# A change to a kernel

A Trainium2 kernel in raw Bass. Each change is traced through the code before it is run; then its result is given, and at the end why.

## The inputs

From the reference program:

~~~python
D_MODEL = 1024
BATCH = 1
SEQ = 1024
DEPTH = 1
N_ATT_HEADS = 4
QK_DIM = 64
V_DIM = 2 * QK_DIM
ATT_QK_WIDTH = N_ATT_HEADS * 2 * QK_DIM
ATT_WIDTH = N_ATT_HEADS * V_DIM
POOL_WINDOWS = (2, 4, 8, 16)
N_POOL_GROUPS = len(POOL_WINDOWS)
POOL_WIDTH = D_MODEL - ATT_WIDTH
POOL_GROUP_DIM = POOL_WIDTH // N_POOL_GROUPS
MIX_WIDTH = ATT_WIDTH + POOL_WIDTH
IN_WIDTH = 2 * ATT_QK_WIDTH + ATT_WIDTH + POOL_WIDTH
N_BUCKETS = 32
MAX_DISTANCE = 128
Q_BLOCK = 128
N_EXPERTS = 32
TOP_K = 4
D_FF = D_MODEL
SWIGLU_LIMIT = 7.0
SWIGLU_ALPHA = 1.702
EXPERT_BLOCK = 128
EPS = 1e-5
kernel_name = "hybrid_diffattn_pool_moe_encoder"
_drawn_inputs = setup_inputs
def setup_inputs(seed: int = 0) -> dict:
    key = jax.random.key(seed)
    ks = jax.random.split(key, 24)
    nrm = lambda k, shape, s: jax.random.normal(k, shape, jnp.float32) * s
    L, D, E, F = DEPTH, D_MODEL, N_EXPERTS, D_FF
    return {
        "x": nrm(ks[0], (BATCH, SEQ, D), 1.0),
        "rel_table": nrm(ks[1], (N_BUCKETS, N_ATT_HEADS), 0.5),
        "norm1": 1.0 + nrm(ks[2], (L, D), 0.05),
        "w_in": nrm(ks[3], (L, D, IN_WIDTH), D ** -0.5),
        "lambda_q1": nrm(ks[4], (L, QK_DIM), 0.1),
        "lambda_k1": nrm(ks[5], (L, QK_DIM), 0.1),
        "lambda_q2": nrm(ks[6], (L, QK_DIM), 0.1),
        "lambda_k2": nrm(ks[7], (L, QK_DIM), 0.1),
        "subln_g": 1.0 + nrm(ks[8], (L, V_DIM), 0.05),
        "w_pool": nrm(ks[9], (L, N_POOL_GROUPS, POOL_GROUP_DIM, POOL_GROUP_DIM), POOL_GROUP_DIM ** -0.5),
        "pool_scale": 1.0 + nrm(ks[10], (L, POOL_WIDTH), 0.1),
        "w_out": nrm(ks[11], (L, MIX_WIDTH, D), MIX_WIDTH ** -0.5),
        "norm2": 1.0 + nrm(ks[12], (L, D), 0.05),
        "w_router": nrm(ks[13], (L, D, E), D ** -0.5),
        "b_router": nrm(ks[14], (L, E), 0.01),
        "w_gate": nrm(ks[15], (L, E, D, F), D ** -0.5),
        "b_gate": nrm(ks[16], (L, E, F), 0.01),
        "w_up": nrm(ks[17], (L, E, D, F), D ** -0.5),
        "b_up": nrm(ks[18], (L, E, F), 0.01),
        "w_down": nrm(ks[19], (L, E, F, D), F ** -0.5),
        "b_down": nrm(ks[20], (L, E, D), 0.01),
        "final_norm": 1.0 + nrm(ks[21], (D,), 0.05),
    }
def setup_inputs(seed=0):
    import zlib
    import numpy as np
    out = dict(_drawn_inputs(seed))
    spreads = {}
    factors = {'b_router': 2.685, 'b_gate': 8.0, 'b_up': 22.55, 'b_down': 8.0}
    for name, (base, spread) in spreads.items():
        noise = np.random.default_rng([zlib.crc32(name.encode()), seed]).standard_normal(out[name].shape)
        drawn = base * np.exp(spread * noise) if base else spread * noise
        out[name] = __import__('jax').numpy.asarray(drawn.astype(out[name].dtype))
    for name, factor in factors.items():
        out[name] = (out[name] * factor).astype(out[name].dtype)
    return out
~~~

## The kernel

This version passes the check below. Parts that the changes do not touch are left out, as marked.

~~~python
import math
from contextlib import ExitStack
import concourse.bass as bass
from concourse import mybir
F32 = mybir.dt.float32
BF16 = mybir.dt.bfloat16
I32 = mybir.dt.int32
U32 = mybir.dt.uint32
ALU = mybir.AluOpType
ACT = mybir.ActivationFunctionType
AX_X = mybir.AxisListType.X
P = 128
SEQ = 1024
D = 1024
TT = SEQ // P
DT = D // P
HALF = 512
HEADS = 4
QK = 64
# ... lines 20 to 23 left out
BIAS_W = 1920
EXPERTS = 32
TOP_K = 4
CHUNK = 128
MAX_ITEMS = SEQ * TOP_K // CHUNK + EXPERTS
BLK = 256
UNIT = 4
KINDS = 3
TABLE = MAX_ITEMS + 3
ROW_SET = 8
ROW_SETS = EXPERTS // ROW_SET
# ... lines 35 to 41 left out
def encoder_kernel(nc, t, out):
    with ExitStack() as ctx:
        def sb(name, cols, dt=F32):
            return ctx.enter_context(nc.sbuf_tensor(name, [P, cols], dt))
        def sem(name):
            return ctx.enter_context(nc.semaphore(name))
# ... lines 48 to 50 left out
        X = sb("x", 8192)
        Z = sb("work", 19552)
        PS = ctx.enter_context(nc.psum_tensor("psum", [P, 8 * HALF], F32))
# ... lines 54 to 59 stand in the diff
        neglam = sb("neglam", 1)
        halfneg = sb("halfneg", UNIT)
# ... lines 62 to 97 left out
        prob = Z[:, 12352:12352 + SETS * 2048].rearrange("p (s m n) -> p s m n", s=SETS, m=2)
        aT = Z[:, 18528:19552].rearrange("p (k n) -> p k n", k=TT)
# ... lines 100 to 106 stand in the diff
        pick = Z[:, 6400:7424].rearrange("p (i k e) -> p i k e", i=TT, k=TOP_K)
        after = Z[:, 8448:8512].bitcast(BF16)
        ones = Z[:, 8512:8576].bitcast(BF16)
        onesf = Z[:, 8576:8704]
        diag = Z[:, 8704:8704 + 4 * TABLE]
# ... lines 112 to 117 left out
        parts_e = parts.rearrange("p (e i c) -> p e i c", e=EXPERTS, i=TT)
        parts_i = parts.rearrange("p (e i c) -> p i e c", e=EXPERTS, i=TT)
        taken = [9000]
        def small(cols):
            taken[0] += cols
            assert taken[0] <= 12288
            return Z[:, taken[0] - cols:taken[0]]
# ... lines 125 to 128 left out
        mask = small(128).bitcast(BF16).rearrange("p (i e) -> p i e", i=TT)
        over = small(7 * EXPERTS).rearrange("p (e c) -> p e c", e=EXPERTS)
        gate = small(32).rearrange("p (i k) -> p i k", i=TT)
        b_r, cnt, nit, endi, shift, onese, is_exp, ejunk, iota_e = (small(EXPERTS) for _ in range(9))
        gsum, ginv, iota_p, iota_t, missing, limits = (small(c) for c in (8, 8, 1, 1, 1, 7))
        of_p, ofc, less = (small(c) for c in (4, 1, 1))
        iota_c = small(CHUNK)
# ... lines 136 to 155 stand in the diff
        last_of, first = bounds[:, 0:TABLE], bounds[:, 2 * TABLE:]
        total = small(2)[0:1, :].bitcast(I32)
# ... lines 158 to 186 left out
        brep_d = nc.dram_tensor("bias_rows_repeated", [HEADS, P, 2048], F32)
# ... lines 188 to 244 left out
        s_lgt = sem("router_logits_ready")
        s_small2 = sem("router_in")
# ... lines 247 to 253 stand in the diff
        s_mask = sem("mask_ready")
        s_rank = sem("rank_psum")
        s_gex = sem("gate_shift_ready")
        s_ge = sem("gate_exp_ready")
# ... lines 258 to 267 stand in the diff
        s_accin = sem("residual_stored")
        s_found = sem("places_ready")
        s_dest = sem("dest_ready")
        s_gates = sem("gates_ready")
        s_parts = sem("parts_ready")
# ... lines 273 to 276 left out
        s_xtp = sem("rows_psum")
        s_xT = sem("xT_ready")
# ... lines 279 to 308 left out
        s_ldve = sem("last_item_step")
# ... lines 310 to 321 left out
        def proj_out(n):
            half, c = divmod(n, 16)
            cols = slice(half * HALF, (half + 1) * HALF)
# ... lines 325 to 335 left out
        def _(sp):
# ... lines 337 to 344 left out
            for dst, src in ((reltab, t["rel_table"]), (onehot, t["onehot"]),
                             (edge[:, :], t["edges"].partition_broadcast(P))):
                sp.dma_start(dst, src).then_inc(s_small, 16)
# ... lines 348 to 355 left out
            for h in range(HEADS):
                sp.wait_ge(s_proj, N_PROJ // 2 + 4 if h < 2 else N_PROJ)
                src = bass.AP(brep_d, h * P * 2048 + P - 1, [[2047, P], [1, BIAS_W]])
# ... lines 359 to 366 stand in the diff
            for n, name in enumerate(("b_gate", "b_up", "b_down")):
                sp.dma_start(brows[:, n * D:(n + 1) * D], t[name][0]).then_inc(s_brow, 16)
            wgu_d = [t[name][0].rearrange("e (k p) n -> p e k n", p=P) for name in ("w_gate", "w_up")]
            wdn_d = t["w_down"][0].rearrange("e (k p) n -> p e k n", p=P)
            def load_gu(m, half, e):
                ks = slice(4 * half, 4 * half + 4)
                src = wgu_d[m][:, e, ks, :]
                if len(src.shape) == 4:
                    src = src.rearrange("p e k n -> p (e k) n")
                sp.dma_start(wgu[:, m, ks, :], src).then_inc(s_wk[half], 16)
            def load_dn(half, e):
                ks = slice(4 * half, 4 * half + 4)
                src = wdn_d[:, e, ks, :]
                if len(src.shape) == 4:
                    src = src.rearrange("p e k n -> p (e k) n")
                sp.dma_start(wdn[:, ks, :], src).then_inc(s_wk[2 + half], 16)
            def bias_rows(b):
                for part in range(3):
                    to = slice(32 * b + part, 32 * b + part + 3 * ROW_SET - 2, 3)
                    dst = brow_sets[to, :].rearrange("p (s n) -> p s n", s=ROW_SETS)
                    for m in range(2):
                        sp.dma_start(dst[:, :, m * BLK:(m + 1) * BLK], bsrc[part, b, :, :, m, :]).then_inc(s_browin, 16)
                    sp.dma_start(dst[:, :, HALF:], dsrc[part, b % 2]).then_inc(s_browin, 16)
# ... lines 390 to 414 left out
            n_items = sp.value_load(total[0:1, 0:1], min_val=EXPERTS, max_val=MAX_ITEMS)
# ... lines 416 to 431 left out
            kind = sp.value_load(items[0:1, bass.ds(n_items + (2 * TABLE - 1), 1)], min_val=0, max_val=KINDS - 1)
# ... lines 433 to 442 left out
        def _(pl):
            step = [0]
            def link(ins):
                step[0] += 1
                ins.then_inc(s_pl, 1)
                pl.wait_ge(s_pl, step[0])
# ... lines 449 to 464 left out
            for g in range(GROUPS):
                src = pT[:, g, :]
                lo, hi = 1, SEQ + 2 * PAD
                for r in range(g + 1):
                    dst = win[:, r % 2, :]
# ... lines 470 to 474 left out
                    src = dst
# ... lines 476 to 516 left out
            def gate_parts(i):
# ... lines 518 to 526 left out
                pl.tensor_copy(parts_i[:, i, :, 5], rest).then_inc(s_parts, 1)
                pl.wait_ge(s_parts, i + 1)
# ... lines 529 to 546 left out
            n_items = pl.value_load(total[0:1, 0:1], min_val=EXPERTS, max_val=MAX_ITEMS)
            with pl.Fori(0, MAX_ITEMS) as j:
                with pl.If(j < n_items - 1):
                    gather_rows(j + 2)
                    pl.wait_ge(s_yr, UNIT * j + 2 * UNIT)
                    pl.sem_inc(s_begin, 1)
                    for b in range(UNIT):
                        pl.indirect_dma_start(acc_d[:, :], bass.IndirectOffsetOnAxis(dest[:, b:b + 1], 0),
                                              yrow[:, b * BLK:(b + 1) * BLK], None,
                                              compute_op=ALU.add).then_inc(s_yst[b], 16)
                    for b in range(UNIT):
                        pl.wait_ge(s_yst[b], 16 * j + 16)
                    pl.sem_inc(s_added, 1)
            pl.wait_ge(s_xg, n_items * 16 + 16)
# ... lines 561 to 567 stand in the diff
                                      bass.IndirectOffsetOnAxis(dest[:, b:b + 1], 0)).then_inc(s_ylast, 16)
            for lo, hi in ((0, 2), (2, 4), (4, 8)):
                pl.wait_ge(s_fss, hi)
                link(pl.tensor_scalar(fms[:, lo:hi], fsum[:, lo:hi], 1.0 / D, EPS, ALU.mult, ALU.add))
# ... lines 572 to 583 left out
        def _(act):
            for dst, src in ((grows[0:8, :], t["norm1"][0].rearrange("(a n) -> a n", n=P)),
# ... lines 586 to 588 left out
                act.dma_start(dst, src).then_inc(s_grows, 16)
# ... lines 590 to 594 left out
            for n in range(0, N_PROJ, 2):
# ... lines 596 to 607 left out
                dst, scale = proj_out(n)
# ... lines 609 to 693 left out
            def move_xT(n, q):
                act.wait_ge(s_xtp, 2 * n + (q + 1))
                act.activation(xT[:, 4 * q:4 * q + 4, :].rearrange("p k c -> p (k c)"), bank(7),
                               ACT.Copy).then_inc(s_xT, 1)
            def choose(e, of_set):
                act.activation(brow, brow_sets[:, of_set], ACT.Copy, scale=of_place[:, e]).then_inc(s_chosen, 1)
# ... lines 700 to 704 left out
            n_items = act.value_load(total[0:1, 0:1], min_val=EXPERTS, max_val=MAX_ITEMS)
            act.sem_inc(s_yr, UNIT)
            act.sem_inc(s_added, 1)
            act.sem_inc(s_aTm, 1)
            def sigmoid(j, b):
                act.wait_ge(s_gu, UNIT * j + b + 1)
                act.activation(sig[:, b, :], bank(b, BLK), ACT.Sigmoid, scale=ALPHA).then_inc(s_sig, 1)
# ... lines 712 to 720 left out
            with act.Fori(0, MAX_ITEMS) as j:
                with act.If(j < n_items - 1):
# ... lines 723 to 731 left out
                    move_xT(j + 1, 1)
# ... lines 733 to 739 stand in the diff
                                       scale=dgate[:, b:b + 1]).then_inc(s_yr, 1)
            last = act.value_load(total[0:1, 1:2], min_val=EXPERTS - 1, max_val=MAX_ITEMS - 1)
            move_xT(n_items, 0)
# ... lines 743 to 747 left out
            act.wait_ge(s_k03, n_items)
# ... lines 749 to 764 left out
        def _(dve):
            step = [0]
            def link(ins):
                step[0] += 1
                ins.then_inc(s_dve, 1)
                dve.wait_ge(s_dve, step[0])
# ... lines 771 to 773 left out
            dve.tensor_scalar(subg[:, :], gains[:, 20:21], 1.0 - LAM_INIT, None, ALU.mult).then_inc(s_gains, 1)
# ... lines 775 to 801 left out
            def proj_moves(half):
                for n in range(half * 16 + 1, half * 16 + 16, 2):
                    dve.wait_ge(s_proj, n + 1)
                    dst, scale = proj_out(n)
# ... lines 806 to 823 left out
            def logits(u, m):
# ... lines 825 to 835 left out
                at = (TT - 1 - i) * P
# ... lines 837 to 859 left out
            def residual(i):
                for q in range(2):
                    n = 2 * i + q
                    dve.wait_ge(s_y1, n + 1)
                    part = xv[:, i, q * HALF:(q + 1) * HALF]
# ... lines 865 to 867 left out
            def norm_rows(i):
# ... lines 869 to 874 left out
                dve.scalar_tensor_tensor(xn[:, i % 2, :], xv[:, i, :], rstd[:, i:i + 1], gain2, ALU.mult,
                                         ALU.mult).then_inc(s_xn, 1)
            def top_k(i):
                dve.wait_ge(s_rsum, i + 1)
                dve.tensor_tensor(logit[:, i, :], bank(6 + i % 2, EXPERTS, P), b_r, ALU.add).then_inc(s_lgt, 1)
# ... lines 880 to 885 left out
                with nc.allow_low_precision(reason="sums of one 1 at most"):
                    dve.tensor_reduce(mask[:, i, :], pick[:, i, :, :].rearrange("p k e -> p e k"), AX_X,
                                      ALU.add).then_inc(s_mask, 1)
                dve.tensor_scalar(gate[:, i, :], top[:, i, 0:TOP_K], top[:, i, 0:1], None,
                                  ALU.subtract).then_inc(s_gex, 1)
            def finish_gates(i):
                dve.wait_ge(s_ge, i + 1)
                link(dve.reciprocal(ginv[:, i:i + 1], gsum[:, i:i + 1]))
                dve.tensor_scalar(gate[:, i, :], gate[:, i, :], ginv[:, i:i + 1], None, ALU.mult).then_inc(s_gates, 1)
            def split_bias(n):
                src, cols = brows[:, n * D:(n + 1) * D], slice(n * D, (n + 1) * D)
# ... lines 897 to 900 left out
                dve.tensor_copy(biasp[0:EXPERTS, cols], src).then_inc(s_split, 1)
                dve.wait_ge(s_split, 5 * n + 1)
                dve.tensor_tensor(brest, src, biasp[0:EXPERTS, cols], ALU.subtract).then_inc(s_split, 1)
                dve.wait_ge(s_split, 5 * n + 2)
                dve.tensor_copy(bmid, brest).then_inc(s_split, 1)
                dve.tensor_copy(biasp[EXPERTS:2 * EXPERTS, cols], brest).then_inc(s_split, 1)
# ... lines 907 to 909 left out
                last = dve.tensor_copy(biasp[2 * EXPERTS:3 * EXPERTS, cols], brest)
                if n == 2:
# ... lines 912 to 919 stand in the diff
                if i < TT:
# ... lines 921 to 930 left out
            dve.scalar_tensor_tensor(slot[:, :, :], bank(5, TT * EXPERTS).rearrange("p (i e) -> p i e", i=TT), 1.0,
                                     mask[:, :, :], ALU.add, ALU.mult).then_inc(s_slot, 1)
# ... lines 933 to 935 left out
            def item_slots(chain, e, n):
                own = slot[:, :, e].rearrange("p i e -> p (i e)")
                chain(dve.scalar_tensor_tensor(col, own, last_of[:, n], own, ALU.is_le, ALU.mult))
                chain(dve.tensor_scalar(col, col, first[:, n], None, ALU.subtract))
# ... lines 940 to 975 stand in the diff
            link(dve.tensor_scalar(nit, nit, 1.0, None, ALU.add))
            link(dve.tensor_tensor_scan(endi, onese, nit, 0.0, ALU.mult, ALU.add))
            link(dve.scalar_tensor_tensor(shift, endi, -float(CHUNK), cnt, ALU.mult, ALU.add))
            link(dve.tensor_scalar(is_exp, endi, iota_p, None, ALU.is_le))
            link(dve.tensor_reduce(of_p[:, 0:1], is_exp, AX_X, ALU.add))
# ... lines 981 to 986 left out
            link(dve.scalar_tensor_tensor(of_p[:, 2:3], of_p[:, 1:2], 97.0, less, ALU.is_lt, ALU.add))
            link(dve.tensor_scalar(of_p[:, 3:4], of_p[:, 1:2], 1.0 - CHUNK, 1.0, ALU.add, ALU.max))
            for n in range(4):
                dve.tensor_scalar(diag[:, n * TABLE:(n + 1) * TABLE], ident[:, 0:TABLE], of_p[:, n:n + 1], None,
                                  ALU.mult).then_inc(s_diag, 1)
# ... lines 992 to 1024 stand in the diff
                dve.tensor_scalar(ucl[:, b, :], bank(b, BLK, BLK), LIMIT + 1.0, 1.0 - LIMIT, ALU.min,
                                  ALU.max).then_inc(s_ucl, 1)
                dve.tensor_tensor(gact[:, b, :], bank(b, BLK), sig[:, b, :], ALU.mult).then_inc(s_sg, 1)
                dve.wait_ge(s_ucl, UNIT * j + b + 1)
                dve.wait_ge(s_sg, UNIT * j + b + 1)
                dve.scalar_tensor_tensor(hid[:, b, :], gact[:, b, :], ACT_LIMIT, ucl[:, b, :], ALU.min,
                                         ALU.mult).then_inc(s_hid, 1)
            with dve.Fori(0, MAX_ITEMS) as j:
                with dve.If(j < n_items - 1):
                    local = [0]
                    def chain(ins):
                        local[0] += 1
# ... lines 1037 to 1068 stand in the diff
            for i in range(TT):
                dve.wait_ge(s_frs, i + 1)
                dve.scalar_tensor_tensor(xv[:, i, :], xv[:, i, :], frs[:, i:i + 1], gfin, ALU.mult,
                                         ALU.mult).then_inc(s_fo, 1)
            dve.wait_ge(s_dps, n_items)
            dve.wait_ge(s_ylast, 16 * UNIT)
            for b in range(UNIT):
                dve.scalar_tensor_tensor(yrow[:, b * BLK:(b + 1) * BLK], bank(4 + b // 2, BLK, (b % 2) * BLK),
                                         dgate[:, b:b + 1], ylast[:, b * BLK:(b + 1) * BLK], ALU.mult,
                                         ALU.add).then_inc(s_fy, 1)
            dve.wait_ge(s_glast, 32)
# ... lines 1080 to 1086 stand in the diff
                dve.scalar_tensor_tensor(yrow[:, b * BLK:(b + 1) * BLK], yrow[:, b * BLK:(b + 1) * BLK], lrs[:, b:b + 1],
                                         glast[:, b * BLK:(b + 1) * BLK], ALU.mult, ALU.mult).then_inc(s_lo, 1)
        @block.tensor
        def _(pe):
# ... lines 1091 to 1156 left out
            def scores(u):
# ... lines 1158 to 1160 left out
                for c in range(2):
                    for m in range(2):
                        rows = slice(m * QK, (m + 1) * QK)
# ... lines 1164 to 1225 left out
            def router(i):
# ... lines 1227 to 1229 left out
                for r in range(2):
                    for c in range(4):
                        at = (6 + i % 2) * HALF
# ... lines 1233 to 1235 left out
            def router_sum(i):
                pe.wait_ge(s_rpart, i + 1)
# ... lines 1238 to 1244 stand in the diff
                    if i == 2:
                        xn_transposes(0)
# ... lines 1247 to 1264 left out
            pe.wait_ge(s_x1, 2 * TT)
            rank(TT - 1).then_inc(s_rank, 1)
# ... lines 1267 to 1304 stand in the diff
            second = pe.value_load(items[0:1, 1:2], min_val=0, max_val=EXPERTS - 1)
# ... lines 1306 to 1319 stand in the diff
            third_expert = pe.alloc_register("third_expert")
            pe.reg_load(next_tokens, items[0:1, TABLE:TABLE + 1])
            pe.reg_load(loaded_expert, items[0:1, 0:1])
# ... lines 1323 to 1326 left out
            def item(j, e, e2, tokens):
                def bias(b):
# ... lines 1329 to 1335 left out
                    cols = P if tokens == 128 else 64 if b < 2 else 32
# ... lines 1337 to 1340 left out
                def gate_up_32(b, ks):
                    for k in ks:
                        for c in range(4):
                            out = PS[32 * c:32 * c + 32, b * HALF:(b + 1) * HALF].rearrange("p (m n) -> p m n", m=2)[:, :, 0:P]
                            at = b * HALF + c * P
                            mm = pe.matmul(out, xT[:, k, 0:32], wgu[:, :, k, at:at + P], start=False, stop=(k == DT - 1))
                    return mm
                def gate_up(b, ks):
                    if tokens == 32:
                        return gate_up_32(b, ks)
                    lo, cols, groups = (0, P, 1) if tokens == 128 else (0, 64, 2) if b < 2 and tokens > 32 else \
# ... lines 1352 to 1365 left out
                def down_bias():
# ... lines 1367 to 1376 left out
                    if tokens in (32, 96):
                        at = 4 * HALF + (2 * BLK if tokens == 96 else 0)
# ... lines 1379 to 1405 left out
                def down_rest():
                    pe.wait_ge(s_aTm, UNIT * j + 2 + 2)
                    at = 4 * HALF + 2 * BLK
# ... lines 1409 to 1418 left out
                def down_32(b, blocks=range(4)):
                    pe.wait_ge(s_aTm, UNIT * j + b + 2)
                    pe.wait_ge(s_wk[2 + b], 16 * e + 16)
                    for c in blocks:
                        for h in range(4):
                            mm = pe.matmul(PS[32 * h:32 * h + 32, 4 * HALF:4 * HALF + BLK],
                                           actT[:, 2 * b, 32 * c:32 * c + 32],
# ... lines 1426 to 1435 stand in the diff
                pe.wait_ge(s_hid, UNIT * j + UNIT)
                if tokens == 32:
                    pe.sem_inc(s_pbegin, 1)
# ... lines 1439 to 1442 left out
                mm.then_inc(s_k03, 1)
                def rows(q):
                    if q == 0:
                        pe.wait_ge(s_xg, 16 * j + 32)
# ... lines 1447 to 1454 stand in the diff
                def hidden(b):
                    transposes(b).then_inc(s_htp, 1 if b < units - 1 else UNIT - b)
                def next_item():
                    pe.reg_load(next_tokens, items[0:1, bass.ds(j + (TABLE + 1), 1)])
                    pe.reg_load(loaded_expert, items[0:1, bass.ds(j + 1, 1)])
                    pe.reg_alu(next_expert, loaded_expert, 0, ALU.max)
                    pe.reg_load(third_expert, items[0:1, bass.ds(j + 3, 1)])
                if tokens == 32:
# ... lines 1463 to 1468 stand in the diff
                    down_32(0, range(0, 2))
# ... lines 1470 to 1472 left out
                if tokens == 64:
# ... lines 1474 to 1479 stand in the diff
                    down_64(0, 0)
# ... lines 1481 to 1483 left out
                    down_64(1, 1).then_inc(s_dps, 1)
# ... lines 1485 to 1490 stand in the diff
                    hidden(1)
                    rows(1)
# ... lines 1493 to 1498 left out
                    down_rest().then_inc(s_dps, 1)
# ... lines 1500 to 1505 stand in the diff
                    gate_up_ends(3)
                    next_item()
                    hidden(2)
                    rows(1)
# ... lines 1510 to 1520 left out
            def run_item(tokens):
                with here(f"experts_{tokens}"):
                    j = pe.snap(turn, min_val=0, max_val=MAX_ITEMS - 1)
                    e = pe.snap(next_expert, min_val=0, max_val=EXPERTS - 1)
                    e2 = pe.snap(third_expert, min_val=0, max_val=EXPERTS - 1)
# ... lines 1526 to 1547 left out
def kernel(**inputs):
# ... lines 1549 to 1558 left out
    at = np.concatenate([np.arange(8), np.arange(SEQ - 8, SEQ)])
    edges = []
    for w in (2, 4, 8, 16):
        lo, hi = np.maximum(at - w // 2, 0), np.minimum(at - w // 2 + w - 1, SEQ - 1)
        edges.append(1.0 / (hi - lo + 1))
    edges = np.concatenate(edges)[None, :].astype(np.float32)
    p, b = np.arange(P)[:, None], np.arange(UNIT)[None, :]
# ... lines 1566 to 1577 stand in the diff
    share[:, :, 0, UNIT] = EPS
# ... lines 1579 to 1594 left out
~~~

## The check

Each version is built for the chip and then run in the instruction-level simulator with its race detector on. The run must end, and the outputs must be finite and agree with the reference within bounds. A version can fail by a data race, a semaphore race, a deadlock, NaN or inf, wrong values, a read of memory that it has not written, or a refusal by the build. The simulator fills memory that was never written with NaN and refuses most reads of bytes that still belong to an earlier tile. The race detector takes semaphore waits and drains, with what follows from them, as order. Queue order serves between TensorE's matmuls and transposes, except in the row-tile case below; on another engine it does not order a compute instruction's write after an earlier compute instruction's read, whatever the distance. It also counts as data races, when nothing orders them, two engines on one PSUM bank and 32-partition quadrant, reads included; two matmuls from different row tiles of one tiling mode into one bank and quadrant; and two Pool instructions in which different Q7 cores both read or both write the same 16 partitions, the cores being counted from each operand's start partition. A wait on an engine's compute instruction covers its earlier compute instructions. Most reads of SBUF or PSUM bytes last written under another tensor's name are refused, padding included.

## Change 1, to the kernel above

~~~diff
--- before.py
+++ after.py
@@ -54,6 +54,11 @@
         xv = X[:, :].rearrange("p (t d) -> p t d", t=TT)
         def bank(b, n=HALF, at=0):
             return PS[:, b * HALF + at:b * HALF + at + n]
+        def index_out(b):
+            return bank(b, CHUNK, BLK)
+        rows_out, next_out = bank(6, 3, 400), bank(6, 1, 404)
+        second_rows_out = bank(5, 3, 400)
+        places_out = bank(6, 2 * UNIT, 408).rearrange("p (b c) -> p b c", c=2)
         ident = sb("ident", P)
         gains = sb("gains", 24)
         subg = sb("subg", 1)
@@ -100,7 +105,6 @@
         xn = Z[:, 0:2048].rearrange("p (b n) -> p b n", b=2)
         h2T = Z[:, 2048:4096].rearrange("p (b k n) -> p b k n", b=2, k=DT)
         w_r = Z[:, 4096:4352].rearrange("p (k e) -> p k e", k=DT)
-        spreadf = Z[:, 4352:5120]
         gain2 = Z[:, 5120:6144]
         junk2 = Z[:, 7424:8448]
         rparts = Z[:, 6144:6400].rearrange("p (b c) -> p b c", b=2)
@@ -136,20 +140,20 @@
         pickT = small(512).bitcast(BF16).rearrange("p (i c) -> p i c", i=TT)
         gpick = Z[:, taken[0] - 512:taken[0] - 512 + TOP_K * EXPERTS].rearrange("p (k e) -> p k e", k=TOP_K)
         pick0 = small(512).bitcast(BF16).rearrange("p (i c) -> p i c", i=TT)
-        spread = small(384).bitcast(BF16).rearrange("p (r c) -> p r c", r=6)
+        sel = small(8).bitcast(BF16)
+        parts_own = small(24).bitcast(BF16).rearrange("p (i c) -> p i c", i=TT)
         onesb = small(64).bitcast(BF16)
         col = small(8)
         idx = small(1).bitcast(U32)
-        new, empty, keep0 = small(1), small(1), small(1)
-        idxb = small(4).bitcast(BF16)
-        found = small(8).rearrange("p (a b) -> p a b", a=2)
-        lost = small(4)
-        later, nextitem = small(8), small(8)
+        new, empty = small(1), small(1)
+        parts_now, parts_next = (small(CHUNK // 2).bitcast(BF16) for _ in range(2))
+        found, lost, later = small(4), small(4), small(8)
         dest = small(4).bitcast(U32)
         dgate = small(4)
-        tables = small(24 + 2 * EXPERTS)
+        tables = small(40 + 2 * EXPERTS)
         place, away, of_row = tables[:, 0:12], tables[:, 12:24], tables[:, 24:24 + EXPERTS]
         of_place = tables[:, 24 + EXPERTS:24 + 2 * EXPERTS]
+        sel_rows = tables[:, 24 + 2 * EXPERTS:]
         items = small(3 * TABLE)[0:1, :].bitcast(I32)
         ends = small(EXPERTS)[0:1, :].bitcast(I32)
         bounds = Z[:, 17536:17536 + 3 * TABLE]
@@ -247,7 +251,7 @@
         s_gain2 = sem("second_gain_in")
         s_brow = sem("bias_in_rows")
         s_tabin = sem("tables_in")
-        s_spread = sem("spread_ready")
+        s_sel = sem("selection_ready")
         s_split = sem("bias_parts_step")
         s_biasp = sem("bias_parts_ready")
         s_c2 = sem("router_constants_ready")
@@ -258,10 +262,12 @@
         s_tab = sem("tables_ready")
         s_wk = sems("weights_in", 4)
         s_pick = sem("pick_ready")
+        s_own = sem("expert_parts_ready")
         s_ips0 = sem("first_rows_psum")
         s_ips = sem("index_psum")
         s_idxb = sem("index_parts_ready")
-        s_rps = sem("spread_psum")
+        s_gps2 = sem("next_rows_psum")
+        s_rps = sem("places_psum")
         s_idx = sem("index_ready")
         s_xg = sem("rows_gathered")
         s_begin = sem("indirect_begun")
@@ -359,8 +365,7 @@
                 sp.dma_start(bias[:, h, :], src).then_inc(s_bias[h], 16)
             sp.dma_start(w_out[:, :, :], t["w_out"][0].rearrange("(c p) n -> p c n", p=P)).then_inc(s_wout, 16)
             sp.wait_ge(s_o, UNITS)
-            sp.dma_start(tables[:, :], t["tables"][:, 0:24 + 2 * EXPERTS]).then_inc(s_tabin, 16)
-            sp.dma_start(spreadf, t["tables"][:, 24 + 2 * EXPERTS:]).then_inc(s_tabin, 16)
+            sp.dma_start(tables[:, :], t["tables"]).then_inc(s_tabin, 16)
             sp.dma_start(gain2, t["norm2"].partition_broadcast(P)).then_inc(s_gain2, 16)
             sp.dma_start(w_r[:, :, :], t["w_router"][0].rearrange("(k p) e -> p k e", p=P)).then_inc(s_small2, 16)
             sp.dma_start(b_r, t["b_router"][0:1, :].partition_broadcast(P)).then_inc(s_small2, 16)
@@ -561,7 +566,7 @@
             pl.wait_ge(s_k03, n_items)
             pl.sem_inc(s_begin, 1)
             pl.memset(lsq[:, UNIT:UNIT + 1], 1.0).then_inc(s_one, 1)
-            pl.wait_ge(s_dest, n_items + 1)
+            pl.wait_ge(s_dest, n_items)
             pl.sem_inc(s_begin, 1)
             for b in range(UNIT):
                 pl.indirect_dma_start(ylast[:, b * BLK:(b + 1) * BLK], None, acc_d[:, :],
@@ -733,7 +738,7 @@
                     move_hidden(j, 3)
                     act.wait_ge(s_biased, j + 1)
                     choose(bass.ds(follower, 1), bass.ds(follower // ROW_SET * (2 * HALF), 2 * HALF))
-                    act.wait_ge(s_dest, j + 2)
+                    act.wait_ge(s_dest, j + 1)
                     act.wait_ge(s_dps, j + 1)
                     for b in range(UNIT):
                         act.activation(yrow[:, b * BLK:(b + 1) * BLK], bank(4 + b // 2, BLK, (b % 2) * BLK), ACT.Copy,
@@ -912,8 +917,9 @@
                     last.then_inc(s_biasp, 1)
             dve.wait_ge(s_small2, 32)
             dve.wait_ge(s_c2, 10)
-            dve.wait_ge(s_tabin, 32)
-            dve.tensor_copy(spread.rearrange("p r c -> p (r c)"), spreadf).then_inc(s_spread, 1)
+            dve.wait_ge(s_tabin, 16)
+            dve.memset(index_out(6), 0.0).then_inc(s_sel, 1)
+            dve.tensor_copy(sel, sel_rows).then_inc(s_sel, 1)
             for i in range(TT + 2):
                 if 1 <= i < TT:
                     norm_rows(i - 1)
@@ -940,36 +946,29 @@
             def compare(dst=pickT):
                 dve.tensor_tensor(dst, iota_c.unsqueeze(1).to_broadcast([P, TT, CHUNK]),
                                   col.unsqueeze(2).to_broadcast([P, TT, CHUNK]), ALU.is_equal).then_inc(s_pick, 1)
+            def own_parts(e):
+                return dve.tensor_copy(parts_own.rearrange("p i c -> p (i c)"),
+                                       parts_e[:, e, :, :].rearrange("p e i c -> p (e i c)"))
             def row_numbers(chain, src):
-                chain(dve.tensor_reduce(new, src, AX_X, ALU.add))
-                chain(dve.scalar_tensor_tensor(empty, new, 1.0, missing, ALU.is_lt, ALU.mult))
-                chain(dve.scalar_tensor_tensor(new, new, -1.0, empty, ALU.add, ALU.add))
+                chain(dve.scalar_tensor_tensor(empty, src, 1.0, missing, ALU.is_lt, ALU.mult))
+                chain(dve.scalar_tensor_tensor(new, src, -1.0, empty, ALU.add, ALU.add))
                 dve.tensor_copy(idx, new).then_inc(s_idx, 1)
-            def index_parts(n):
-                src = bank(5 if isinstance(n, int) and n == 1 else 6, 6, BLK)
-                if isinstance(n, int) and n == 0:
-                    dve.tensor_scalar(idxb[:, 0:6], src, keep0, None, ALU.mult).then_inc(s_idxb, 1)
-                else:
-                    dve.tensor_copy(idxb[:, 0:6], src).then_inc(s_idxb, 1)
-                dve.wait_ge(s_idxb, n + 1)
-            def places(chain, n, kind):
-                dve.wait_ge(s_rps, n + 1)
-                src = PS[:, bass.ds(kind * 24 + (6 * HALF + BLK + 8), 24)]
-                chain(dve.tensor_reduce(found.rearrange("p a b -> p b a"),
-                                        src.rearrange("p (b a c) -> p b a c", b=UNIT, a=2), AX_X, ALU.add))
-                chain(dve.scalar_tensor_tensor(lost, found[:, 0, :], 1.0, away[:, bass.ds(kind * 4, 4)],
+            def first_row_numbers(src):
+                link(dve.tensor_reduce(new, src, AX_X, ALU.add))
+                row_numbers(link, new)
+            def places(chain, kind):
+                chain(dve.scalar_tensor_tensor(lost, places_out[:, :, 0], 1.0, away[:, bass.ds(kind * 4, 4)],
                                                ALU.is_lt, ALU.mult))
-                chain(dve.scalar_tensor_tensor(found[:, 0, :], found[:, 0, :], float(UNIT),
+                chain(dve.scalar_tensor_tensor(found, places_out[:, :, 0], float(UNIT),
                                                place[:, bass.ds(kind * 4, 4)], ALU.mult, ALU.add))
-                chain(dve.tensor_tensor(later[:, 0:4], found[:, 0, :], lost, ALU.add))
-                dve.tensor_copy(later[:, 4:8], found[:, 1, :]).then_inc(s_found, 1)
-                dve.wait_ge(s_found, n + 1)
+                dve.tensor_tensor(later[:, 0:4], found, lost, ALU.add).then_inc(s_found, 1)
+                dve.tensor_copy(later[:, 4:8], places_out[:, :, 1]).then_inc(s_found, 1)
             compare(pick0)
             finish_gates(TT - 1)
             dve.wait_ge(s_rank, 2)
             link(dve.tensor_copy(cnt, bank(4, EXPERTS)))
             dve.wait_ge(s_ips0, 1)
-            row_numbers(link, bank(6, 3, BLK))
+            first_row_numbers(rows_out)
             link(dve.tensor_tensor(over, cnt.unsqueeze(2).to_broadcast([P, EXPERTS, 7]),
                                    limits.unsqueeze(1).to_broadcast([P, EXPERTS, 7]), ALU.is_gt))
             link(dve.tensor_reduce(nit, over, AX_X, ALU.add))
@@ -992,33 +991,30 @@
             dve.tensor_copy(ends, endi[0:1, :]).then_inc(s_tab, 1)
             link(dve.tensor_copy(total[0:1, 0:1], endi[0:1, EXPERTS - 1:EXPERTS]))
             link(dve.tensor_scalar(total[0:1, 1:2], endi[0:1, EXPERTS - 1:EXPERTS], -1.0, None, ALU.add))
-            def shift_places(n):
-                dve.tensor_copy(nextitem, later).then_inc(s_dest, 1)
-                dve.wait_ge(s_dest, n + 1)
             dve.wait_ge(s_tps, 1)
             dve.tensor_copy(items, PS[0:1, 3 * HALF:3 * HALF + 3 * TABLE]).then_inc(s_tab, 1)
             dve.tensor_copy(bounds, bank(3, 3 * TABLE, TABLE)).then_inc(s_tab, 1)
             dve.wait_ge(s_tab, 3)
             dve.sem_inc(s_hid, UNIT)
-            link(dve.tensor_scalar(keep0, iota_p, last_of[:, 0:1], None, ALU.is_lt))
+            dve.sem_inc(s_found, 2)
             e1 = dve.value_load(items[0:1, 1:2], min_val=0, max_val=EXPERTS - 1)
             item_slots(link, bass.ds(e1, 1), slice(1, 2))
+            compare()
+            dve.wait_ge(s_ips0, 2)
+            first_row_numbers(second_rows_out)
             dve.wait_ge(s_parts, TT)
-            compare()
+            own_parts(bass.ds(e1, 1)).then_inc(s_own, 1)
             dve.wait_ge(s_ips, 1)
-            index_parts(0)
+            dve.scalar_tensor_tensor(parts_now, iota_c, last_of[:, 0:1], index_out(6), ALU.is_lt,
+                                     ALU.mult).then_inc(s_idxb, 1)
             dve.wait_ge(s_ips, 2)
-            dve.wait_ge(s_rps, 1)
-            index_parts(1)
-            row_numbers(link, idxb[:, 0:3])
-            kind0 = dve.value_load(items[0:1, 2 * TABLE:2 * TABLE + 1], min_val=0, max_val=KINDS - 1)
-            places(link, 0, kind0)
-            shift_places(0)
+            dve.tensor_copy(parts_next, index_out(5)).then_inc(s_idxb, 1)
             e2 = dve.value_load(items[0:1, 2:3], min_val=0, max_val=EXPERTS - 1)
             item_slots(link, bass.ds(e2, 1), slice(2, 3))
+            own_parts(bass.ds(e2, 1)).then_inc(s_own, 1)
             compare()
             LOOP0 = step[0]
-            PER = 11
+            PER = 8
             n_items = dve.value_load(total[0:1, 0:1], min_val=EXPERTS, max_val=MAX_ITEMS)
             def unit(j, b):
                 dve.wait_ge(s_sig, UNIT * j + b + 1)
@@ -1037,32 +1033,42 @@
                         ins.then_inc(s_dve, 1)
                         dve.wait_ge(s_dve, j * PER + (LOOP0 + local[0]))
                     e3 = dve.value_load(items[0:1, bass.ds(j + 3, 1)], min_val=0, max_val=EXPERTS - 1)
-                    kind = dve.value_load(items[0:1, bass.ds(j + (2 * TABLE + 1), 1)], min_val=0, max_val=KINDS - 1)
-                    places(chain, j + 1, kind)
+                    kind = dve.value_load(items[0:1, bass.ds(j + 2 * TABLE, 1)], min_val=0, max_val=KINDS - 1)
+                    dve.wait_ge(s_rps, j + 1)
+                    places(chain, kind)
+                    dve.wait_ge(s_ips, j + 3)
+                    chain(dve.tensor_copy(parts_now, parts_next))
+                    dve.tensor_copy(parts_next, index_out(6)).then_inc(s_idxb, 1)
                     for b in range(UNIT):
-                        if b == 0:
-                            dve.wait_ge(s_ips, j + 3)
-                            index_parts(j + 2)
                         unit(j, b)
                     dve.wait_ge(s_xtp, 2 * j + 3)
-                    row_numbers(chain, idxb[:, 0:3])
+                    dve.wait_ge(s_gps2, j + 1)
+                    row_numbers(chain, next_out)
+                    dve.wait_ge(s_found, 2 * j + 4)
                     dve.wait_ge(s_added, j + 1)
-                    chain(dve.tensor_copy(dest, nextitem[:, 0:4]))
-                    chain(dve.tensor_copy(dgate, nextitem[:, 4:8]))
-                    shift_places(j + 1)
+                    chain(dve.tensor_copy(dest, later[:, 0:4]))
+                    dve.tensor_copy(dgate, later[:, 4:8]).then_inc(s_dest, 1)
                     item_slots(chain, bass.ds(e3, 1), bass.ds(j + 3, 1))
+                    own_parts(bass.ds(e3, 1)).then_inc(s_own, 1)
                     compare()
                     assert local[0] == PER
             last = dve.value_load(total[0:1, 1:2], min_val=EXPERTS - 1, max_val=MAX_ITEMS - 1)
-            dve.wait_ge(s_rps, n_items + 1)
-            dve.sem_inc(s_found, 1)
+            kind = dve.value_load(items[0:1, bass.ds(n_items + (2 * TABLE - 1), 1)], min_val=0, max_val=KINDS - 1)
+            ended = [0]
+            def last_step(ins):
+                ended[0] += 1
+                ins.then_inc(s_ldve, 1)
+                dve.wait_ge(s_ldve, ended[0])
+            dve.wait_ge(s_rps, n_items)
+            places(last_step, kind)
+            dve.wait_ge(s_ips, n_items + 2)
+            dve.sem_inc(s_idxb, 1)
             unit(last, 0)
             unit(last, 1)
+            dve.wait_ge(s_found, 2 * n_items + 2)
             dve.wait_ge(s_added, n_items)
-            dve.tensor_copy(dest, nextitem[:, 0:4]).then_inc(s_ldve, 1)
-            dve.tensor_copy(dgate, nextitem[:, 4:8]).then_inc(s_ldve, 1)
-            dve.wait_ge(s_ldve, 2)
-            dve.sem_inc(s_dest, 1)
+            last_step(dve.tensor_copy(dest, later[:, 0:4]))
+            dve.tensor_copy(dgate, later[:, 4:8]).then_inc(s_dest, 1)
             unit(last, 2)
             unit(last, 3)
             dve.wait_ge(s_gfin, 16)
@@ -1080,7 +1086,7 @@
             dve.wait_ge(s_ltps, 1)
             dve.tensor_tensor(lprod, bank(7, 3 * (UNIT + 1)).unsqueeze(1).to_broadcast([P, UNIT, 3 * (UNIT + 1)]), share,
                               ALU.mult).then_inc(s_ldve, 1)
-            dve.wait_ge(s_ldve, 3)
+            dve.wait_ge(s_ldve, ended[0] + 1)
             dve.tensor_reduce(ltot, lprod, AX_X, ALU.add).then_inc(s_lms, 1)
             dve.wait_ge(s_lrs, 1)
             for b in range(UNIT):
@@ -1238,7 +1244,7 @@
                 pe.matmul(bank(6 + i % 2, EXPERTS, P), rparts[:, i % 2, :], of_row, start=True,
                           stop=True).then_inc(s_rsum, 1)
             pe.wait_ge(s_small2, 32)
-            pe.wait_ge(s_tabin, 32)
+            pe.wait_ge(s_tabin, 16)
             for i in range(2, TT + 2):
                 if i < TT:
                     out_proj(2 * i)
@@ -1267,38 +1273,30 @@
             for i in range(TT):
                 mm = pe.matmul(bank(4, EXPERTS), ones, mask[:, i, :], start=(i == 0), stop=(i == TT - 1))
             mm.then_inc(s_rank, 1)
-            def index(n, e, width=6, picks=pickT, at=6):
-                pe.wait_ge(s_pick, max(n, 0) + 1 if isinstance(n, int) else n + 1)
+            def first_rows(n, e, picks, dst):
+                pe.wait_ge(s_pick, n + 1)
                 for i in range(TT):
-                    mm = pe.matmul(bank(at, width, BLK), picks[:, i, :],
-                                   parts_e[:, e, i, 0:width].rearrange("p e c -> p (e c)"),
+                    mm = pe.matmul(dst, picks[:, i, :], parts_e[:, e, i, 0:3].rearrange("p e c -> p (e c)"),
                                    start=(i == 0), stop=(i == TT - 1))
-                return mm
+                mm.then_inc(s_ips0, 1)
+            def index(n, own=parts_own, picks=pickT, at=6):
+                pe.wait_ge(s_pick, n + 1)
+                if not isinstance(n, int) or n > 0:
+                    pe.wait_ge(s_own, n)
+                for r in range(2):
+                    for g in range(4):
+                        i = 4 * r + g
+                        mm = pe.matmul(index_out(at)[32 * g:32 * g + 6, :],
+                                       own[:, i, :], picks[:, i, :], start=(r == 0), stop=(r == 1))
+                mm.then_inc(s_ips, 1)
             def row_transposes(q):
                 for c in range(4):
                     k = 4 * q + c
                     mm = pe.transpose(bank(7, P, c * P), xg[:, k * P:(k + 1) * P], ident[:, :])
                 mm.then_inc(s_xtp, 1)
-            def spread_index(n):
-                pe.wait_ge(s_idxb, n + 1)
-                def rows(r, kind, b, reps=1):
-                    src = idxb[:, 0:6]
-                    if reps > 1:
-                        src = src.unsqueeze(1).to_broadcast([P, reps, 6])
-                    dst = bank(6, 6 * reps, BLK + 8 + 24 * kind + 6 * b)
-                    if reps > 1:
-                        dst = dst.rearrange("p (b c) -> p b c", b=reps)
-                    return pe.matmul(dst, spread[:, r, :], src, start=True, stop=True)
-                rows(0, 0, 0, 4)
-                rows(1, 1, 0, 2)
-                rows(4, 1, 2)
-                rows(5, 1, 3)
-                for b in range(UNIT):
-                    mm = rows(2 + b, 2, b)
-                mm.then_inc(s_rps, 1)
             pe.wait_ge(s_tokid, 3)
             pe.wait_ge(s_lgt, TT)
-            index(-1, slice(0, 1), 3, picks=pick0).then_inc(s_ips0, 1)
+            first_rows(0, slice(0, 1), pick0, rows_out)
             pe.wait_ge(s_diag, 4)
             pe.matmul(bank(3, 4 * TABLE), onesf, diag, start=True, stop=True).then_inc(s_tps, 1)
             pe.wait_ge(s_tab, 3)
@@ -1306,14 +1304,13 @@
             n_items = pe.value_load(total[0:1, 0:1], min_val=EXPERTS, max_val=MAX_ITEMS)
             pe.wait_ge(s_xg, 16)
             row_transposes(0)
-            pe.wait_ge(s_idx, 1)
-            pe.wait_ge(s_parts, TT)
-            index(0, slice(0, 1), picks=pick0).then_inc(s_ips, 1)
+            first_rows(1, bass.ds(second, 1), pickT, second_rows_out)
             pe.wait_ge(s_xT, 1)
             row_transposes(1)
-            index(1, bass.ds(second, 1), at=5).then_inc(s_ips, 1)
-            pe.wait_ge(s_spread, 1)
-            spread_index(0)
+            pe.wait_ge(s_parts, TT)
+            pe.wait_ge(s_sel, 2)
+            index(0, parts_e[:, 0, :, :], pick0)
+            index(1, at=5)
             next_tokens = pe.alloc_register("next_tokens")
             loaded_expert = pe.alloc_register("loaded_expert")
             next_expert = pe.alloc_register("next_expert")
@@ -1426,10 +1423,30 @@
                                            wdn[:, 4 * b + c, h * BLK:(h + 1) * BLK], start=False,
                                            stop=(4 * b + c == DT - 1))
                     return mm
+                def place_of(blocks, slots, cols):
+                    rows = parts_now[:, slots]
+                    n = slots.stop - slots.start
+                    if n < P:
+                        rows = rows.unsqueeze(1).to_broadcast([P, P // n, n])
+                    return pe.matmul(places_out[:, blocks, :].rearrange("p b c -> p (b c)"), rows, sel[:, cols],
+                                     start=True, stop=True)
+                def own_places():
+                    if tokens == 128:
+                        mm = place_of(slice(0, 4), slice(0, 128), slice(0, 8))
+                    if tokens == 96:
+                        place_of(slice(0, 2), slice(0, 64), slice(0, 4))
+                        mm = place_of(slice(2, 4), slice(64, 96), slice(6, 10))
+                    if tokens == 64:
+                        mm = place_of(slice(0, 4), slice(0, 64), slice(4, 12))
+                    if tokens == 32:
+                        mm = place_of(slice(0, 4), slice(0, 32), slice(6, 14))
+                    mm.then_inc(s_rps, 1)
+                def next_rows():
+                    pe.wait_ge(s_idxb, j + 3)
+                    pe.wait_ge(s_idx, j + 2)
+                    pe.matmul(next_out, parts_next, sel[:, 0:1], start=True, stop=True).then_inc(s_gps2, 1)
                 units = 2 if tokens == 32 else {64: 2, 96: 3, 128: 4}[tokens]
                 pe.wait_ge(s_aTm, UNIT * j + 1)
-                pe.wait_ge(s_found, j + 1)
-                spread_index(j + 1)
                 pe.wait_ge(s_chosen, j + 1)
                 pe.wait_ge(s_xT, 2 * j + 1)
                 pe.wait_ge(s_wk[0], 32 * e + 32)
@@ -1447,8 +1464,10 @@
                     pe.wait_ge(s_xT, 2 * j + 2 + q)
                     row_transposes(q)
                 rows(0)
-                pe.wait_ge(s_found, j + 2)
-                index(j + 2, bass.ds(e2, 1)).then_inc(s_ips, 1)
+                pe.wait_ge(s_idxb, j + 2)
+                pe.wait_ge(s_found, 2 * j + 2)
+                own_places()
+                index(j + 2)
                 pe.wait_ge(s_wk[1], 32 * e + 32)
                 def gate_up_ends(b):
                     gate_up(b, range(4, DT)).then_inc(s_gu, 1 if b < units - 1 else UNIT - b)
@@ -1463,6 +1482,7 @@
                     gate_up_ends(0)
                     gate_up_ends(1)
                     next_item()
+                    next_rows()
                     hidden(0)
                     rows(1)
                     down_bias()
@@ -1474,6 +1494,7 @@
                     gate_up_ends(0)
                     gate_up_ends(1)
                     next_item()
+                    next_rows()
                     hidden(0)
                     rows(1)
                     down_bias()
@@ -1485,6 +1506,7 @@
                 if tokens == 96:
                     gate_up_ends(0)
                     gate_up_ends(1)
+                    next_rows()
                     hidden(0)
                     gate_up_ends(2)
                     next_item()
@@ -1500,6 +1522,7 @@
                 if tokens == 128:
                     gate_up_ends(0)
                     gate_up_ends(1)
+                    next_rows()
                     hidden(0)
                     gate_up_ends(2)
                     hidden(1)
@@ -1566,12 +1589,13 @@
     halves = np.where(b < 2, 2 * (p // 64) + b, p // 32)
     block = np.stack([b + 0 * p, halves, p // 32 + 0 * b], 1)
     slots = np.stack([p + 0 * b, np.where(b < 2, p % 64, 32 * b + p % 32), 32 * b + p % 32], 1)
-    spread = np.stack([np.arange(P), np.arange(P) % 64] + [32 * n + np.arange(P) % 32 for n in range(UNIT)])
-    spread = (np.arange(P)[:, None, None] == spread[None, :, :]).reshape(P, 6 * P)
+    part = np.arange(P)[:, None] % 32
+    sel = np.concatenate([np.tile(np.concatenate([part < 3, (part >= 3) & (part < 6)], 1), (1, UNIT)),
+                          np.zeros((P, 2 * UNIT))], 1)
     of_row = np.arange(P)[:, None] % EXPERTS == np.arange(EXPERTS)[None, :]
     of_place = np.arange(P)[:, None] % EXPERTS // 3 == np.arange(EXPERTS)[None, :] % ROW_SET
     tables = np.concatenate([(block - UNIT).reshape(P, 12), (UNIT * (SEQ + slots) + UNIT).reshape(P, 12), of_row,
-                             of_place, spread], 1).astype(np.float32)
+                             of_place, sel], 1).astype(np.float32)
     same = np.concatenate([p % n == np.arange(P)[None, :] % n for n in (64, 32)], 1).astype(np.float32)
     gain = inputs["final_norm"].reshape(UNIT, BLK)[block.transpose(1, 0, 2)].reshape(KINDS * P, D)
     share = np.zeros((KINDS, UNIT, 3, UNIT + 1), np.float32)
~~~

### Trace

1. Hunks in order.
- Helpers: `index_out(b)` is columns 256–383 of bank b. `rows_out` is bank 6 columns 400–402, `next_out` column 404, `places_out` columns 408–415. `second_rows_out` is bank 5 columns 400–402.
- `spreadf` and `spread` go; `sel`, `parts_own`, `parts_now`, `parts_next` and `sel_rows` come.
- Semaphores: `s_spread` becomes `s_sel`; `s_own` and `s_gps2` are new.
- SP: one tables DMA, so the waits on `s_tabin` fall from 32 to 16.
- Pool and ACT: `s_dest` thresholds drop by one.
- DVE prologue: memset of `index_out(6)`, cast of `sel`.
- DVE helpers: `own_parts`, `row_numbers`, `first_row_numbers`, `places` rewritten.
- DVE before the loop: order changed, `sem_inc(s_found, 2)`, PER from 11 to 8.
- DVE loop and last item: `places` now handles the current item.
- PE prologue: `first_rows`, and a column-tiled `index`; `spread_index` removed.
- PE item: `own_places`, `next_rows`, and moved waits.
- Host: the `sel` table.

2. Table shapes. `sel_rows` starts at 24+64=88 of 40+64=104 columns, so it is 16 wide. `small(8).bitcast(BF16)` is also 16 wide. The host table is 12+12+32+32+16=104 columns. The DMA fills the whole tile and adds 16, which matches both `wait_ge(s_tabin, 16)` lines. Each of the 8 sel pairs picks parts 0–2 and 3–5 of each 32-row group, or zero. For 96 tokens, columns 6:10 give one real pair (block 2) and one zero pair (block 3). For 32 tokens, 6:14 give one real pair and three zeros. These agree with a block count of 2+1 and of 1.

3. Step counter. Do the chained steps of one DVE trip equal PER = 8? `places` chains 2, the `parts_now` copy 1, `row_numbers` 2, the `dest` copy 1, `item_slots` 2. The sum is 8.

4. `index` accumulation. Each g writes partitions 32g..32g+5 and r=0 carries `start`. On trn2 the Trainium skill's PSUM page says `first_mm` clears bits over the bank in the quadrants written only. Four groups in four quadrants therefore do not clear one another. Rows 6–31 of each quadrant are not written. In bank 6 the memset zeroed them and `sel` multiplies them by zero. In bank 5 they keep older data; the lines that wrote them are left out, so finiteness there is not shown.

5. Does the memset meet PE in bank 6? It follows `s_tabin`, which SP issues after `s_o >= UNITS`. The banks used by `out_proj` are left out, so this stays open.

6. Prologue counts.
- `s_pick`: `compare(pick0)` makes 1, the e1 compare 2, the e2 compare 3. `first_rows(0)` wants 1, `first_rows(1)` wants 2, `index(0)` wants 1, `index(1)` wants 2.
- `s_ips0` goes 1, 2.
- `index(0)` writes bank 6 after `rows_out` was read there: PE waited `s_xg` 16, whose gather uses idx made from that read. The removed `s_idx` wait is covered, provided the hidden Pool gather waits on `s_idx`.
- `index(1, at=5)` writes bank 5 after the DVE read of `second_rows_out`: it waits `s_own` 1, incremented by `own_parts`, which DVE issues after `first_row_numbers`. That read was linked and waited for.
- `parts_now` and `parts_next` raise `s_idxb` to 2.

7. SBUF reuse in the loop.
- `parts_own` is rewritten in trip j after `s_ips >= j+3`, when `index(j+2)` has read it; `pickT` likewise.
- `parts_next` is rewritten after the same wait, and PE's `next_rows` of item j-1 precedes that index on PE. Its read for the `parts_now` copy is chained.
- `parts_now` is rewritten after `s_rps >= j+1`, when `own_places` has finished.
- `later` is rewritten after chained steps that follow the `dgate` copy, so that read has finished.

8. PE item loop, thresholds. At item 0 PE waits `s_idxb` 2 (prologue) and `s_found` 2 (the `sem_inc`). Then `own_places()` makes `s_rps` 1. Next `index(2)` waits `s_pick` 3 and `s_own` 2, both raised before the DVE loop. Then `s_ips` becomes 3, DVE copies `parts_next`, and `s_idxb` is 3. `next_rows` waits `s_idxb` 3 and `s_idx` 2, and `s_gps2` becomes 1. DVE waits `s_gps2` 1. No cycle appears. At the last item DVE raises `s_idxb` by hand to n_items+2, which `next_rows` needs; `s_idx` is n_items+1 by then.

9. Bank 6 between engines. The question is what separates the DVE reads of `places_out` from the next PE write to bank 6. PE issues:
`own_places()` and then directly `index(j + 2)`.
DVE issues `dve.wait_ge(s_rps, j + 1)` and then `places(chain, kind)`, three of whose instructions read `places_out`: `places_out[:, :, 0]` twice and `places_out[:, :, 1]` once. All are in bank 6, all 128 partitions.
`index(j+2)` writes `index_out(6)`, bank 6, partitions 0–5, 32–37, 64–69, 96–101, so every quadrant.

10. Candidates for an order, at j=0. `index(2)` waits `s_pick` 3 and `s_own` 2; DVE raises both before the loop, thus before `places` of trip 0. The `s_found` wait in front of `own_places` is for 2, met by the `sem_inc`; the value that says `places(0)` is done is 4. Nothing before `index(2)` asks for 4. In the other direction, DVE waits `s_ips` 3 only after `places`. So the PE writes of `index(2)` and the three DVE reads are both released by the end of `own_places`, with nothing between them.

11. Middle trip j=5: `index(7)` waits `s_pick` 8 and `s_own` 7, raised at the end of DVE trip 4. `s_found` is asked to be 12, from trip 4; `places(5)` gives 14. The same gap stands. At the last item, `places(last_step, kind)` follows `s_rps >= n_items` while PE runs `index(n_items+1)`, the same again. The version before had `pe.wait_ge(s_found, j + 2)` directly before `index`, and that wait was completed by `places(j+1)`. The new threshold moved ahead of `own_places` and no longer covers this.

12. Different columns do not help. The PSUM page of the Trainium skill says disjoint columns of one bank and quadrant still collide, and that no stall protects them. The check counts it as a data race.

13. Other bank 6 pairs: `next_rows` writes after `s_idxb` j+3, so after the DVE copy of `index_out(6)`. Item j+1's `own_places` waits `s_idxb` j+3 but what of the read of `next_out`? It also waits `s_found` 2j+4, and `row_numbers` comes later than that in DVE trip j. However, item j+1 first passes `s_chosen` and `s_xT` 2j+3, which needs the gather of item j+1 and so an earlier `s_idx`, not this one. `index(j+3)` needs `s_own` j+3, after it; `own_places` of j+1 has no such printed wait, except `s_hid` and the hidden ones. ACT's `s_dest` wait before `yrow` also matters only later. This one is a possible second conflict.

14. Weighing. Step 9 is unordered on every item and every schedule, starting with item 0. Nothing certain comes earlier: the prologue counts close and no deadlock shows. The stale rows of bank 5 and the memset are only open questions. The forecast is a PSUM bank conflict in bank 6 between PE's `index` and the DVE reads of `places_out`.

Verdict before the run: it fails with a data race (chance of passing: 6 in 100).

### Result

The version was refused by the build.

~~~text
AssertionError: matmul: the stationary operand (lhsT) lowers to [[39104, 128], [0, 4], [1, 32]], which must be a [K, M] pattern with exactly one free dimension (got 3 dims including the partition dim); slice or rearrange lhsT so its free dims merge (the compiler back end: "RHS AP can only have one free dimension")
  line 1549, in run_item: item(j, e, e2, tokens)
  line 1469, in item: own_places()
  line 1442, in own_places: mm = place_of(slice(0, 4), slice(0, 32), slice(6, 14))
  line 1431, in place_of: return pe.matmul(places_out[:, blocks, :].rearrange("p b c -> p (b c)"), rows, sel[:, cols],
~~~

## Trying a fix

The build refuses the stationary operand `[[39104, 128], [0, 4], [1, 32]]`: 128 partitions, then two free dimensions where one is allowed. For 32 tokens `place_of` takes `parts_now[:, 0:32]`, and its added `unsqueeze(1).to_broadcast([P, P // n, n])` repeats it 4 times with step 0, which cannot merge with step 1. The 64-token call and both 96-token calls broadcast likewise. The repair must still put the result on all 128 partitions; one matmul per output column group, as in `gate_up_32`, needs no copied operand. Steps 9 to 11 also hold: `index(j + 2)` must wait for `s_found` at 2j+4. Likely the hidden transposes share bank 6, so `next_out` should be read before `unit(j, 0)` releases them.

~~~diff
--- before.py
+++ after.py
@@ -1040,9 +1040,9 @@
                     chain(dve.tensor_copy(parts_now, parts_next))
                     dve.tensor_copy(parts_next, index_out(6)).then_inc(s_idxb, 1)
-                    for b in range(UNIT):
-                        unit(j, b)
                     dve.wait_ge(s_xtp, 2 * j + 3)
                     dve.wait_ge(s_gps2, j + 1)
                     row_numbers(chain, next_out)
+                    for b in range(UNIT):
+                        unit(j, b)
                     dve.wait_ge(s_found, 2 * j + 4)
                     dve.wait_ge(s_added, j + 1)
@@ -1425,10 +1425,9 @@
                     return mm
                 def place_of(blocks, slots, cols):
-                    rows = parts_now[:, slots]
                     n = slots.stop - slots.start
-                    if n < P:
-                        rows = rows.unsqueeze(1).to_broadcast([P, P // n, n])
-                    return pe.matmul(places_out[:, blocks, :].rearrange("p b c -> p (b c)"), rows, sel[:, cols],
-                                     start=True, stop=True)
+                    for at in range(0, P, n):
+                        mm = pe.matmul(places_out[at:at + n, blocks, :].rearrange("p b c -> p (b c)"),
+                                       parts_now[:, slots], sel[:, cols], start=True, stop=True)
+                    return mm
                 def own_places():
                     if tokens == 128:
@@ -1466,6 +1465,6 @@
                 rows(0)
                 pe.wait_ge(s_idxb, j + 2)
-                pe.wait_ge(s_found, 2 * j + 2)
                 own_places()
+                pe.wait_ge(s_found, 2 * j + 4)
                 index(j + 2)
                 pe.wait_ge(s_wk[1], 32 * e + 32)
~~~

Each stationary operand now has one free dimension of 128, 64 or 32, and the outputs tile the 128 partitions. The wait at 2j+4 closes after `places` of the same item, which needs only `own_places`, so no cycle arises; PER stays 8. `next_rows` precedes `hidden(0)` in every variant, so reading early cannot block it. What remains open is the prologue memset in bank 6, the stale rows of bank 5 and the left-out waits, which the refusal hid. Chance of passing: 62 in 100.

The patched version failed with a data race.

~~~text
RaceCondition: Single-core race (core 0)
WRITE(work) without proper synchronization with prior op READ(work) which is Pool instruction #239, but this WRITE is only synchronized with Pool instructions through #204.
Prior Instruction I-753 :  PL TensorTensor wait:S[pool_step]>=155 out=[dt.float32@work_set+10248:[[19552, 128], [1, 64]]] in=[dt.float32@work_set+10248:[[19552, 128], [1, 64]], dt.float32@work_set+10312:[[19552, 128], [1, 64]]] op=AluOpType.add  update:S[pool_step]++1
Current Instruction I-2775 : DVE TensorTensor wait:S[dve_step]>=128 out=[dt.bfloat16@work_set+20496:[[39104, 128], [1, 1024]]] in=[dt.float32@work_set+10120:[[19552, 128], [0, 8], [1, 128]], dt.float32@work_set+11368:[[19552, 128], [1, 8], [0, 128]]] op=AluOpType.is_equal  update:S[pick_ready]++1
~~~

### A second try, on top of the first

The first try's refusal is gone: the kernel builds, and a fault it hid now shows. The prior access is Pool's `TensorTensor`, reading float32 words 10248 to 10375 of `work`; the write is DVE's `compare()`, whose bf16 offset 20496 is word 10248. `gpick` is laid over the first 128 words of `pickT`, and Pool likely uses it in `gate_parts`, which raises `s_parts`. Pool's read is instruction 239, while DVE is synchronized only through 204. Before the change `dve.wait_ge(s_parts, TT)` stood directly before this `compare()`; change 1 put the compare, `dve.wait_ge(s_ips0, 2)` and `first_row_numbers` ahead of it. The repair must restore that wait before the first write to `pickT`; it still covers `own_parts`. `compare(pick0)` writes other words.

~~~diff
--- before.py
+++ after.py
@@ -1000,8 +1000,8 @@
             e1 = dve.value_load(items[0:1, 1:2], min_val=0, max_val=EXPERTS - 1)
             item_slots(link, bass.ds(e1, 1), slice(1, 2))
+            dve.wait_ge(s_parts, TT)
             compare()
             dve.wait_ge(s_ips0, 2)
             first_row_numbers(second_rows_out)
-            dve.wait_ge(s_parts, TT)
             own_parts(bass.ds(e1, 1)).then_inc(s_own, 1)
             dve.wait_ge(s_ips, 1)
~~~

After `s_parts` reaches TT Pool has finished with `gpick`, so `compare()` may overwrite it. The wait stands where the passing version had it, after `item_slots` for `e1`, and `finish_gates(TT - 1)` comes earlier on DVE, so a cycle is unlikely. `first_rows(1, ...)` merely starts later. The run stopped before the item loop was judged, so the repaired bank 6 order, the stale rows of bank 5 and the final values are still untested; these carry most of the risk. Chance of passing: 66 in 100.

The patched version passed the check.

The run confirms all three edits and the moved wait together (the patched version was not run on a chip). The patch cures both faults shown; no run tested the bank 6 edits alone, and the early `next_out` read guesses at left-out lines. It gives up the overlap of `places` with `index(j + 2)` and of the `e1` compare with Pool's `gate_parts`; separate words for `gpick` would spare the latter. The Pool code that uses `gpick` is left out: the message gives the words that Pool reads, and that the read lies in `gate_parts` is inferred. The refusal that the second try speaks of was that of change 1; the first try built.

## Why change 1 failed

Outside `perf_mode=DoubleRow`, which this kernel does not use, the builder takes a stationary operand only as [K, M] with exactly one free dimension; the [K, M] rule comes from the message. Before the change `spread_index` broadcast only its moving operand `src`, and its stationary `spread[:, r, :]` was plain.

The second fault's rule: a write over words another engine still reads needs a wait that covers that read, directly or through other waits. `dve.wait_ge(s_parts, TT)`, ahead of the compare, had supplied it.

On a chip. The build refuses this version, so no program exists and nothing reaches a chip.

The trace in hindsight. Step 2 checked the columns that `place_of` passes, but no step wrote out the pattern of its stationary operand, which stood in the printed code. Step 14 was therefore wrong to say that nothing certain comes earlier than the bank conflict: the refusal by the build does.

Step 1 noted "order changed" and step 6 counted `s_pick`, but neither asked what the wait on `s_parts` had protected when `compare()` moved ahead of it. The line that lays `gpick` over `pickT` was printed. Closing counts do not show that reused memory is free.

Steps 9 to 12 named a third fault, bank 6 written by `index(j + 2)` while DVE runs `places`. By the printed waits it stands, but no run showed it: the build stopped first, and the next run already had the new `s_found` threshold. In the patched version `index(j + 2)` waits for 2j + 4.

Step 13 was too quick to suspect `own_places` of item j+1 against the read of `next_out`. Item j+1 runs `rows(0)`, with `s_xg` at 16j + 48, before `own_places`. That count needs the gather of item j+2, which likely follows `row_numbers` of trip j.

To carry over. When a change gives a matmul a broadcast or rearranged stationary operand, write out its [step, count] list for every size it is built with, and check that the free dims merge into one. When it moves a write ahead of a wait, look for every access to the same memory, under any name, that the wait protected.
